# A change to a kernel

A Trainium2 kernel in raw Bass. Each change is traced through the code before it is run; then its result is given, and at the end why.

## The inputs

From the reference program:

~~~python
D_MODEL = 2048
BATCH = 1
SEQ = 256
DEPTH = 1
HEAD_DIM = 64
SCALE = HEAD_DIM ** -0.5
Q_BLOCK = 128
NORM_EPS = 1e-6
NEG = -1e30
TINY = 1e-30
DIL_GROUPS = ((128, 1), (512, 4), (2048, 16))
N_DIL_GROUPS = 3
A_HEADS = 8
A_WIDTH = A_HEADS * HEAD_DIM
B_HEADS = 16
B_KV_GROUPS = 2
B_HEADS_PER_GROUP = B_HEADS // B_KV_GROUPS
CMP_LEN = 32
CMP_STRIDE = 16
CMP_HIDDEN = 256
SEL_LEN = 64
SEL_TOPK = 16
SEL_LOCAL = 2
FORCED_SCORE = 1e6
WIN = 512
B_WIDTH = B_HEADS * HEAD_DIM
C_HEADS = 8
C_VDIM = 2 * HEAD_DIM
C_WIDTH = C_HEADS * C_VDIM
N_BUCKETS = 32
BIAS_MAX_DIST = 2048
N_BIAS_A = N_DIL_GROUPS * A_HEADS
N_BIAS_HEADS = N_BIAS_A + B_HEADS + C_HEADS
D_FF = 4 * D_MODEL
N_BRANCHES = 3
IN_SPLITS = (
    3 * N_DIL_GROUPS * A_HEADS * HEAD_DIM,
    B_HEADS * HEAD_DIM,
    6 * B_KV_GROUPS * HEAD_DIM,
    3 * B_HEADS,
    C_HEADS * 2 * HEAD_DIM,
    C_HEADS * 2 * HEAD_DIM,
    C_HEADS * C_VDIM,
    N_BRANCHES * D_MODEL,
)
IN_COLS = sum(IN_SPLITS)
def setup_inputs(seed: int = 0) -> dict:
    key = jax.random.key(seed)
    ks = jax.random.split(key, 24)
    f32 = jnp.float32
    L = DEPTH
    def w(k, shape, fan_in):
        return jax.random.normal(k, shape, f32) * fan_in ** -0.5
    def gain(k, shape):
        return 1.0 + 0.02 * jax.random.normal(k, shape, f32)
    return {
        "x": jax.random.normal(ks[0], (BATCH, SEQ, D_MODEL), f32),
        "rel_bias": 0.2 * jax.random.normal(ks[1], (N_BUCKETS, N_BIAS_HEADS), f32),
        "w_in": w(ks[2], (L, D_MODEL, IN_COLS), D_MODEL),
        "cmp_k_pos": 0.2 * jax.random.normal(ks[3], (L, CMP_LEN, HEAD_DIM), f32),
        "cmp_v_pos": 0.2 * jax.random.normal(ks[4], (L, CMP_LEN, HEAD_DIM), f32),
        "cmp_k_w1": w(ks[5], (L, CMP_LEN * HEAD_DIM, CMP_HIDDEN), CMP_LEN * HEAD_DIM),
        "cmp_k_w2": w(ks[6], (L, CMP_HIDDEN, HEAD_DIM), CMP_HIDDEN),
        "cmp_v_w1": w(ks[7], (L, CMP_LEN * HEAD_DIM, CMP_HIDDEN), CMP_LEN * HEAD_DIM),
        "cmp_v_w2": w(ks[8], (L, CMP_HIDDEN, HEAD_DIM), CMP_HIDDEN),
        "diff_lambda": 0.1 * jax.random.normal(ks[9], (L, 4, HEAD_DIM), f32),
        "diff_norm": gain(ks[10], (L, C_VDIM)),
        "w_branch_a": w(ks[11], (L, A_WIDTH, D_MODEL), A_WIDTH),
        "w_branch_b": w(ks[12], (L, B_WIDTH, D_MODEL), B_WIDTH),
        "w_branch_c": w(ks[13], (L, C_WIDTH, D_MODEL), C_WIDTH),
        "w_out": w(ks[14], (L, D_MODEL, D_MODEL), D_MODEL),
        "norm_mix_pre": gain(ks[15], (L, D_MODEL)),
        "norm_mix_post": gain(ks[16], (L, D_MODEL)),
        "norm_mlp_pre": gain(ks[17], (L, D_MODEL)),
        "norm_mlp_post": gain(ks[18], (L, D_MODEL)),
        "w_up": w(ks[19], (L, D_MODEL, D_FF), D_MODEL),
        "w_down": w(ks[20], (L, D_FF, D_MODEL), D_FF),
    }
def setup_inputs(seed=0):
    import zlib
    import numpy as np
    out = dict(_drawn_inputs(seed))
    spreads = {}
    factors = {'cmp_k_pos': 78.403,
     'diff_lambda': 3.712,
     'diff_norm': 3.6,
     'norm_mix_post': 10.626,
     'norm_mlp_pre': 36.152,
     'norm_mlp_post': 60.346,
     'cmp_v_pos': 2.842}
    for name, (base, spread) in spreads.items():
        noise = np.random.default_rng([zlib.crc32(name.encode()), seed]).standard_normal(out[name].shape)
        drawn = base * np.exp(spread * noise) if base else spread * noise
        out[name] = jnp.asarray(drawn.astype(out[name].dtype))
    for name, factor in factors.items():
        out[name] = (out[name] * factor).astype(out[name].dtype)
    return out
~~~

## The kernel

This version passes the check below. Parts that the changes do not touch are left out, as marked.

~~~python
import math
from collections import namedtuple
from contextlib import ExitStack
import concourse.bass as bass
from concourse import mybir
from concourse.alu_op_type import AluOpType as ALU
F32 = mybir.dt.float32
F32R = mybir.dt.float32r
ACT = mybir.ActivationFunctionType
AX = mybir.AxisListType.X
P = 128
D = 2048
SEQ = 256
HD = 64
DFF = 8192
KC = D // P
W = 512
UR = 2
RING = 4
LEAD = 3
EPS = 1e-6
# ... lines 22 to 25 left out
NCMP = 15
# ... lines 27 to 31 left out
B_LAST = 304
CH = KC // UR
ORDER = [("qk_a", 6, CH), ("v_a", 3, CH), ("q_b", 2, CH), ("kv_b", 2, CH), ("qk_c", 4, CH), ("v_c", 2, CH),
         ("gate", 12, CH), ("branch", 4, 10), ("out", 4, CH),
         ("up0", 8, CH), ("down0", 4, 16), ("up1", 8, CH), ("down1", 4, 16)]
U0, C0 = {}, {}
_u = _c0 = 0
# ... lines 39 to 45 stand in the diff
S_OF = {"branch": 0, "out": 2, "down1": 2, "gate": 2, "up0": 2, "up1": 2}
T_OF = {"v_a": 0, "v_c": 0, "gate": 0, "out": 0, "down0": 0, "down1": 0}
V0, S0, T0 = {}, {}, {}
# ... lines 49 to 56 stand in the diff
A_OUT = [18, 18, 24, 30, 30, 30, 37, 37, 43, 49, 49, 49]
A_EXP = [1, 2, 4]
def attention_pairs():
# ... lines 60 to 80 left out
    for p, slot in enumerate(slots):
# ... lines 82 to 94 left out
SLOTS = range(-3 * CH, NSLOT)
BR_PAIR = [1, 0, 2]
BLOCKS_AT = [92, 93, 97, 98, 102, 103, 107, 108]
# ... lines 98 to 104 stand in the diff
    return SLOT_BANKS[(2 * c + t) % 3]
def stage_steps(n):
    return 5 + sum(slot < n for slot in STAGE_T)
def pairs_transposed(n):
    return sum(pr.t < n for pr in PAIRS)
# ... lines 110 to 117 stand in the diff
MID_READY[0, 1] = ("mid_aside", 1)
class Pos:
    def __init__(self, k, per=0, i=0):
        self.k, self.per, self.i = k, per, i
    def __add__(self, n):
        return Pos(self.k + n, self.per, self.i)
    def count(self, n=0):
        if isinstance(self.i, int):
            return self.k + n + self.per * self.i
        return self.i * self.per + (self.k + n)
    def loads(self):
        r = 16 * (self.k // RING + 1)
        if isinstance(self.i, int):
            return r + 16 * (self.per // RING) * self.i
        return self.i * (16 * (self.per // RING)) + r
# ... lines 133 to 135 left out
def trunk(nc, x, rel_bias, w_in, cmp_k_pos, cmp_v_pos, cmp_k_w1, cmp_k_w2, cmp_v_w1, cmp_v_w2, diff_lambda,
# ... lines 137 to 143 left out
    def sem(name):
        if name not in sems:
            sems[name] = ctx.enter_context(nc.semaphore(name))
        return sems[name]
# ... lines 148 to 151 left out
    def put(region, name, shape, dt=F32, at=None):
        size = 4 * math.prod(shape[1:])
        off = marks[region] if at is None else regions[region][0] + at
        off = (off + 31) // 32 * 32
        assert off + size <= regions[region][0] + regions[region][1], (name, off + size)
        if at is None:
            marks[region] = off + size
        return nc.alloc_sbuf_tensor_at(name, shape, dt, offset=base + off)
    ident = put("small", "ident", [P, P])
    columns = put("small", "columns", [P, 64])
    ssq_parts = put("small", "ssq_parts", [P, 4, 2, 4])
    rstd_q = put("small", "rstd_q", [P, 2])
    rstd_half = put("small", "rstd_half", [P, 2])
    ssq = put("small", "ssq", [P, 4, 2])
    mean = put("small", "mean", [P, 4, 2])
    root = put("small", "root", [P, 4, 2])
# ... lines 168 to 173 stand in the diff
    coef = put("small", "coef", [P, 2, 2, 2])
    rsum = put("small", "rsum", [P, 2, 2])
    a_negmax = put("small", "a_negmax", [P, 2, 4, 3])
    a_sums = put("small", "a_sums", [P, 2, 4, 3])
    a_min = put("small", "a_min", [P, 2, 4])
# ... lines 179 to 182 left out
    c_mean = put("small", "c_mean", [P, 2, 8])
    c_root = put("small", "c_root", [P, 2, 8])
    c_rstd = put("small", "c_rstd", [P, 2, 8])
    c_gain = put("small", "c_gain", [P, 1])
    bmask = put("small", "bmask", [P, 2, NCMP])
# ... lines 188 to 194 stand in the diff
    h_hi = put("h", "h_hi", [P, KC, SEQ], F32R)
    h_lo = put("h", "h_lo", [P, KC, SEQ], F32R)
    q_a = put("u", "q_a", [P, 12, SEQ], at=0)
    k_a = put("u", "k_a", [P, 12, SEQ], at=12288)
# ... lines 199 to 206 left out
    q_b = put("u", "q_b", [P, 8, SEQ], at=53248)
# ... lines 208 to 214 left out
    u_hi = put("u", "u_hi", [P, 32, SEQ], F32R, at=0)
    u_lo = put("u", "u_lo", [P, 32, SEQ], F32R, at=32768)
# ... lines 217 to 219 left out
    bias = put("f", "bias", [P, 4, SEQ], at=20480)
# ... lines 221 to 228 left out
    c_square = put("f", "c_square", [P, 2, P], at=56832)
    hid_rows = put("f", "hid_rows", [P, 2, 256], at=20480)
    hid = put("f", "hid", [P, 3, 8 * NCMP], at=22528)
# ... lines 232 to 237 stand in the diff
    onehot = put("f", "onehot", [32, 512], at=1024)
    dmask = put("f", "dmask", [48, 512], at=3072)
    rel = put("f", "rel", [32, 48], at=5120)
# ... lines 241 to 246 left out
    mid = put("f", "mid", [P, 2, D], at=0)
    y = put("f", "y", [P, 2, D], at=16384)
    gain_row = put("f", "gain_row", [P, D], at=32768)
# ... lines 250 to 255 stand in the diff
    w_out_v = w_out.rearrange("l (c p) n -> p (l c) n", p=P)
    w_up_v = w_up.rearrange("l (c p) n -> p (l c) n", p=P)
    w_down_v = w_down.rearrange("l (c p) n -> p (l c) n", p=P)
    w_br_v = [w.rearrange("l (c p) n -> p (l c) n", p=P) for w in (w_branch_a, w_branch_b, w_branch_c)]
    BR_UNITS = [2, 4, 4]
# ... lines 261 to 287 left out
    def _(sp):
        def load(u, slot, view, kc, col, cols=W):
# ... lines 290 to 292 left out
        def chunk(u, view, kc, n, col, cols=W, s0=0):
            for j in range(n):
                load(u + j, (s0 + j) % RING, view, kc + UR * j, col, cols)
        def load_x(b, lo=0, hi=W, name="x_loaded"):
# ... lines 297 to 329 left out
            sp.wait_ge(sem("evac_s"), Pos(S0["gate"] + 2, 2, c).count())
# ... lines 331 to 343 left out
        for n in range(4):
            gates_at = {4: [(0, 2)] if n else [], 6: [] if n else [(0, 2)], 7: [(1, 0)], 9: [(1, 1)]}
            for b in range(3):
                for j in range(BR_UNITS[b]):
                    before = sum(BR_UNITS[:b]) + j
# ... lines 349 to 351 left out
                    if n == 0 and before == 3:
                        sp.wait_ge(sem("o_split_lo"), 10)
# ... lines 354 to 368 left out
        for h in range(2):
            with sp.Fori(0, 4) as i:
                up(h, i)
            with sp.Fori(0, 4) as i:
                down(h, i)
        stores = 0
        for t in range(2):
            for lo, hi in RESULT_COLS[t]:
# ... lines 377 to 383 stand in the diff
        def load(dst, src, name="const_loaded"):
            pool.dma_start(dst, src).then_inc(sem(name), 16)
# ... lines 386 to 393 left out
        pool.memset(blocks_t[:, :, :, 2 * NCMP:32], 0.0).then_inc(sem("blocks_zero"), 1)
        pool.wait_ge(sem("blocks_zero"), 1)
        pool.wait_ge(sem("table_stored"), 16)
        for p, pr in enumerate(PAIRS):
            for d in range(2):
                m = 2 * p + d
                wait(pool, sem("logits_ready"), m - 3)
                pool.dma_start(bias[:, m % 4, :], hankel[pr.row + pr.row_step * d]).then_inc(
                    sem(f"bias_loaded{m % 4}"), 16)
        def load_w1(v, i, slot):
            dst, src = ((w1k, cmp_k_w1), (w1v, cmp_v_w1))[v]
            pool.wait_ge(sem("unit_used"), XS + slot)
# ... lines 406 to 408 left out
        for v, i, slot in ((0, 2, 125), (1, 1, 127), (0, 0, 129), (0, 1, 131), (0, 3, 133), (1, 0, 135)):
            load_w1(v, i, slot)
        pool.wait_ge(sem("pv_done"), NPAIR)
        for v, i, slot in ((1, 2, 138), (1, 3, 140)):
            load_w1(v, i, slot)
        w2_k = cmp_k_w2.rearrange("l (c p) n -> p (l c) n", p=P)
# ... lines 415 to 421 stand in the diff
        pool.wait_ge(sem("gates_stored"), 16 * 12)
        pool.dma_start(gain_row[:, :], bass.AP(norm_mix_post.tensor, 0, [[0, P], [1, D]])).then_inc(sem("gain_loaded"), 16)
        pool.wait_ge(sem("merge_done"), 4)
        for t in range(2):
            pool.dma_start(mid[:, t, :], x[0, t * P:(t + 1) * P, :]).then_inc(sem("x_again"), 16)
        pool.wait_ge(sem("x_again"), 32)
        pool.wait_ge(sem("evac_v"), V0["up0"] - 2)
        pool.wait_ge(sem("rstd_steps1"), 6)
        pool.tensor_scalar(y[:, 0, W:2 * W], y[:, 0, W:2 * W], rstd[:, 1, 0:1], None, ALU.mult).then_inc(
            sem("mid_scaled"), 1)
        pool.wait_ge(sem("mid_scaled"), 1)
        pool.tensor_tensor(mid[:, 0, W:2 * W], y[:, 0, W:2 * W], mid[:, 0, W:2 * W], ALU.add).then_inc(sem("mid_aside"), 1)
        pool.wait_ge(sem("evac_v"), V0["up0"])
        pool.dma_start(gain_row[:, :], bass.AP(norm_mlp_post.tensor, 0, [[0, P], [1, D]])).then_inc(sem("gain_loaded"), 16)
    @block.tensor
    def _(pe):
        def unit(u, slot, hi, lo, kc, pair, cols=W, first=False, last=False, free=None):
            pe.wait_ge(sem("lo_ready"), u.count(1))
            for t in range(2):
                if free is not None:
                    for name, value in free[t]:
                        wait(pe, sem(name), value)
                acc = ps[:, 2 * pair + t, 0:cols]
                for k in range(UR):
                    tok = slice(t * P, (t + 1) * P)
                    a, b = first and k == 0, last and k == UR - 1
                    pe.matmul(acc, hi[:, kc + k, tok], w_hi[:, slot, k, 0:cols], start=a, stop=False)
                    pe.matmul(acc, hi[:, kc + k, tok], w_lo[:, slot, k, 0:cols], start=False, stop=False)
                    mm = pe.matmul(acc, lo[:, kc + k, tok], w_hi[:, slot, k, 0:cols], start=False, stop=b)
# ... lines 451 to 466 stand in the diff
            for j in range(first, n):
                if before and j in before:
                    before[j]()
                pe.wait_ge(sem("lo_ready"), (u + j).count(1))
# ... lines 471 to 479 stand in the diff
                    mm.then_inc(sem("unit_used"), 1)
        def transposed(t, source, ready):
# ... lines 482 to 485 left out
            for q in range(4):
                for h in range(2):
                    tr = pe.transpose(ps[:, T_BANK + q // 2, 256 * (q % 2) + P * h:256 * (q % 2) + P * h + P],
                                      source(q, h), ident[:, :])
            tr.then_inc(sem("transposed"), 1)
        def first_chunk(k, u, src, ready, free, also=None):
            def pair(g):
                ready(g)
                wait(pe, sem(f"h_lo{k}"), 2 * (g - 3))
                for c in range(2):
                    for t in range(2):
                        kc = 2 * g + c
                        tr = pe.transpose(ps[:, 2 + g % 4, 256 * c + P * t:256 * c + P * t + P],
                                          src[:, t, kc * P:(kc + 1) * P], ident[:, :])
                tr.then_inc(sem(f"h_t{k}"), 1)
# ... lines 501 to 520 left out
        def warm(n):
            for _ in range(n):
                pe.matmul(ps[:, 1, 0:64], filler[:, :], filler[:, 0:64], start=True, stop=True)
# ... lines 524 to 531 left out
        def ordered_unit(j, free, then=None):
# ... lines 533 to 552 left out
            mm.then_inc(sem("unit_used"), 1)
# ... lines 554 to 561 left out
        def tiles_out(t, slot, name, n, per=0, i=0):
            e, es = Pos(V0[name] + n, per, i), Pos(S0[name] + n, per, i)
            return lambda: transposed(t, stage_tiles(slot), [("evac_v", e.count()), ("evac_s", es.count())])
# ... lines 565 to 603 left out
                mm.then_inc(sem("unit_used"), 1)
            elif s == CH - 1:
                mm.then_inc(sem("half_done"), 1)
# ... lines 607 to 615 left out
                pe.wait_ge(sem("evac_v"), V0["v_a"])
                pe.wait_ge(sem("evac_s"), S0["v_a"])
# ... lines 618 to 620 left out
                pe.wait_ge(sem("evac_v"), V0["q_b"] + c + 1)
                pe.wait_ge(sem("evac_s"), S0["q_b"] + c + 1)
# ... lines 623 to 680 left out
        def compress_first(v):
# ... lines 682 to 686 left out
            for c in range(KC):
                strip = slice(32 * (c % 4), 32 * (c % 4) + 32)
                mm = pe.matmul(ps[strip, 2 + v, 0:256], blocks_t[:, v, c, :], (w1k, w1v)[v][:, c, :],
                               start=c < 4, stop=c >= KC - 4)
            mm.then_inc(sem("hidden_rows"), 1)
        def hidden_transposes():
            pe.wait_ge(sem("hidden_copied"), 1)
            for v in range(2):
                for hc in range(2):
                    at = P * (2 * v + hc)
                    tr = pe.transpose(ps[:, 2, at:at + P], hid_rows[:, v, hc * P:(hc + 1) * P], ident[:, :])
            tr.then_inc(sem("hidden_mm"), 1)
        def compress2():
# ... lines 700 to 704 left out
            for g in range(2):
                for hc in range(2):
                    mm = pe.matmul(ps[:, 3, 64 + 64 * g:128 + 64 * g],
                                   hid_v[:, hc, g, :, :].rearrange("p a n -> p (a n)"), w2v[:, hc, :],
                                   start=hc == 0, stop=hc == 1)
            mm.then_inc(sem("compressed_mm"), 1)
# ... lines 711 to 721 stand in the diff
            for n in range(8):
                q, t = n // 2, n % 2
                tr = pe.transpose(ps[:, 4 + n // 4, P * (n % 4):P * (n % 4) + P],
                                  cmp_p[:, t, 4 * q:4 * q + 4, :].rearrange("p a n -> p (a n)"), ident[:, :])
            tr.then_inc(sem("cmp_pt"), 1)
        def cmp_outputs():
            pe.wait_ge(sem("cmp_pt_copied"), 1)
            for h in range(8):
                q, e = h // 2, h % 2
                mm = pe.matmul(ps[:, 2 + h // 2, 256 * (h % 2):256 * (h % 2) + 256],
                               vc_diag[:, q // 2, 2 * e:2 * e + 2, :].rearrange("p a n -> p (a n)"),
                               cmp_pt[:, 2 * q:2 * q + 2, :].rearrange("p a n -> p (a n)"), start=True, stop=True)
            mm.then_inc(sem("cmp_pv"), 1)
        def output_transposes(j):
# ... lines 736 to 739 left out
            for c in range(2):
                for t in range(2):
                    tr = pe.transpose(ps[:, C_BANKS[j % 2], 256 * c + P * t:256 * c + P * t + P],
# ... lines 743 to 749 stand in the diff
            s = n % CH
            if s in (0, CH - 2):
                slot_half(n, 0)
# ... lines 753 to 767 left out
        for n in range(4):
            for b in range(3):
                before = sum(BR_UNITS[:b])
                t = Pos(T0["branch"] + n - 1)
                between = [] if (n == 0 or b != 1) else [
                    lambda t=t, n=n: transposed(t, lambda q, h: br_stage[:, (n - 1) % 2, h, q * P:(q + 1) * P],
                                                [("merge_done", n)])]
                chunk(Pos(U0["branch"] + 10 * n + before), BR_UNITS[b], o_hi, o_lo, BR_KC[b], BR_PAIR[b],
                      s0=(10 * n + before) % RING, between=between,
                      free=[[("evac_v", V0["branch"] + 2 * (3 * n + b - 3) + 1 + h if n else 0),
                             ("evac_s", S0["branch"] if n == 0 and b == 1 else 0)] for h in range(2)])
        def plain(name, i, n, hi, lo, between=(), before_last=None):
# ... lines 780 to 806 left out
        u3 = Pos(U0["out"] + 3 * CH)
        chunk(u3, 4, h_hi, h_lo, 0, 0, free=[[("evac_v", V0["out"] + 1 + t)] for t in range(2)], ends=False)
        half_pass(u3, CH, h_hi, h_lo, 0, 0, 4)
        half_pass(u3, CH, h_hi, h_lo, 0, 1, 4, {7: lambda: [mid_pair(0), mid_pair(1)]})
        def up_first():
            u = Pos(U0["up0"])
            for t in range(2):
                for j in range(4):
                    pe.wait_ge(sem("h_lo2"), 2 * (4 * t + j) + 2)
                    pe.wait_ge(sem("lo_ready"), (u + j).count(1))
                    for k in range(UR):
# ... lines 818 to 820 left out
                        mm = pe.matmul(ps[:, 6 + t, :], h_lo[:, kc, tok], w_hi[:, j, k, :], start=False, stop=False)
                    if t == 1:
                        mm.then_inc(sem("unit_used"), 1)
# ... lines 824 to 834 left out
        def up(name, i, between):
            for c in range(2):
                e = Pos(S0[name] + 2 * (c - 2), 4, i)
                free = [[("evac_s", e.count(1 + h))] for h in range(2)]
                if isinstance(i, int):
                    free = [[("evac_v", V0[name])], [("evac_s", S0[name])]] if c == 0 else None
# ... lines 841 to 843 left out
                chunk(Pos(U0[name] + CH * c, 2 * CH, i), CH, h_hi, h_lo, 0, c, free=free,
                      between=between if c == 0 else [up_tiles(name, 0, i)])
        for h in range(2):
            up(f"up{h}", 0, ())
            with pe.Fori(1, 4) as i:
# ... lines 849 to 860 stand in the diff
        def split(u, slot):
            if isinstance(u.count(), int) and u.count() >= UNITS:
                return
            act.wait_ge(sem(f"raw_loaded{slot}"), u.loads())
            wait(act, sem("unit_used"), u.count(1 - RING))
            act.activation(w_hi[:, slot, :, :], raw[:, slot, :, :], ACT.Copy).then_inc(sem("hi_ready"), 1)
        def chunk(u, n, s0=0, after=None, early=None):
            for j in range(n):
                if early and j == n - 1:
                    early()
                split(u + (j + LEAD), (s0 + j + LEAD) % RING)
                for f in (after or {}).get(j, ()):
                    f()
        def copy_out(dst, pair, e, scale=None):
            u_done, count = e
            act.wait_ge(sem("unit_used"), u_done)
            act.activation(dst, ps[:, 2 * pair + 1, 0:dst.shape[-1]], ACT.Copy,
                           scale=1.0 if scale is None else scale).then_inc(sem("evac_s"), 1)
        def t_out(t, dst):
            act.wait_ge(sem("transposed"), t.count(1))
            act.activation(dst, ps[:, T_BANK + 1, :].rearrange("p (a n) -> p a n", a=2), ACT.Copy).then_inc(
                sem("tevac_s"), 1)
        def t_split(t, dst, scale=1.0):
            act.wait_ge(sem("transposed"), t.count(1))
            act.activation(dst, ps[:, T_BANK:T_BANK + 2, :].rearrange("p b (a n) -> p (b a) n", a=2), ACT.Copy,
                           scale=scale).then_inc(sem("tevac_s"), 1)
        def square(k, t, b, src):
            return act.activation(squares[:, :], src, ACT.Square, accum_out=ssq_parts[:, k, t, b])
# ... lines 889 to 944 left out
            act.wait_ge(sem("unit_used"), XS + CH * (c + 1))
# ... lines 946 to 954 left out
            act.activation(dst, ps[:, slot_bank(c, 1), 0:cols], ACT.Copy, scale=scale).then_inc(sem("evac_s"), 1)
# ... lines 956 to 963 left out
                act.wait_ge(sem("half_done"), C0["gate"] + c + 1)
                wait(act, sem("gates_stored"), 16 * c)
            else:
                act.wait_ge(sem("unit_used"), U0["gate"] + CH * (c + 1))
            act.activation(stage[:, 0, h, :], ps[:, slot_bank(c + 10, h), :], ACT.Tanh, scale=rstd_half[:, h:h + 1]).then_inc(
                sem("evac_s"), 1)
# ... lines 970 to 999 left out
        def take(p):
# ... lines 1001 to 1004 left out
            if pr.kind == "a":
                act.wait_ge(sem("table_stored"), 16)
                act.activation(o_at[:, pr.out, :], src, ACT.Copy).then_inc(sem("o_taken"), 1)
            elif pr.kind == "b":
                act.activation(o_bt[:, pr.out - 4, :], src, ACT.Copy).then_inc(sem("o_taken"), 1)
# ... lines 1010 to 1017 left out
        def bgate_tanh():
            act.wait_ge(sem("bgate_steps"), 1)
            act.activation(head_gates[:, :, :, :], head_gates[:, :, :, :], ACT.Tanh, scale=0.5).then_inc(
                sem("bgate_tanh"), 1)
        def gelu_tanh():
            act.wait_ge(sem("gelu_steps"), 4)
            act.activation(hid[:, 2, :], hid[:, 1, :], ACT.Tanh, scale=math.sqrt(2.0 / math.pi)).then_inc(
                sem("gelu_tanh"), 1)
# ... lines 1026 to 1031 stand in the diff
        def o_split(q):
            if q < 2:
                act.wait_ge(sem("hidden_rows"), 2)
                act.activation(o_hi[:, 2 * q:2 * q + 2, :], o_at[:, 2 * q:2 * q + 2, :], ACT.Copy).then_inc(
                    sem("o_split_hi"), 1)
            elif q < 6:
# ... lines 1038 to 1040 left out
                act.activation(o_hi[:, 8 + 2 * q:10 + 2 * q, :], ps[:, C_BANKS[q % 2], :].rearrange("p (a n) -> p a n", a=2),
                               ACT.Copy, scale=c_gain[:, 0:1]).then_inc(sem("o_split_hi"), 1)
            else:
# ... lines 1044 to 1050 stand in the diff
            c, s = divmod(n, CH)
            if s == CH - 1 and c >= 10:
                gate_tanh(c - 10, 0)
            split(Pos(XS + n + LEAD), (s + LEAD) % RING)
# ... lines 1055 to 1078 left out
                        act.wait_ge(sem("half_done"), Pos(C0[name], 1, i).count(1))
                    else:
                        act.wait_ge(sem("unit_used"), Pos(U0[name], CH, i).count(CH))
                    src = ps[:, 2 * i + t, :]
                else:
                    act.wait_ge(sem("evac_v"), Pos(V0[name] + t + 1, 2, i).count())
                    src = y[:, t, bass.ds(i * W, W)]
                act.wait_ge(sem("evac_s"), Pos(S0[name] + t, 2, i).count())
                square(k, t, bass.ds(i, 1), src).then_inc(sem("evac_s"), 1)
# ... lines 1088 to 1097 left out
                act.wait_ge(sem("half_done"), C0["out"] + 4)
            else:
                act.wait_ge(sem("unit_used"), U0["up0"])
            act.wait_ge(sem("evac_s"), S0["up0"] - 2 + t)
            square(1, t, slice(3, 4), ps[:, t, :]).then_inc(sem("evac_s"), 1)
# ... lines 1103 to 1118 left out
        u3, u4 = Pos(U0["out"] + 3 * CH), Pos(U0["up0"])
# ... lines 1120 to 1157 left out
        def up(name, i, h):
            u, t = Pos(U0[name], 2 * CH, i), Pos(T0[name], 2, i)
            def relu(c):
                act.wait_ge(sem("half_done"), Pos(C0[name] + c + 1, 2, i).count())
                bank = 6 if name == "up0" and isinstance(i, int) and c == 0 else 2 * c
                act.activation(up_stage[:, c, 0, :], ps[:, bank, :], ACT.Relu, scale=rstd[:, 2, 0:1]).then_inc(sem("evac_s"), 1)
                act.wait_ge(sem("unit_used"), (u + CH * (c + 1)).count())
                act.activation(up_stage[:, c, 1, :], ps[:, bank + 1, :], ACT.Relu, scale=rstd[:, 2, 1:2]).then_inc(sem("evac_s"), 1)
# ... lines 1166 to 1171 left out
        def down(h, i):
# ... lines 1173 to 1175 left out
            if h == 0:
                act.wait_ge(sem("unit_used"), u.count(16))
                act.activation(y[:, 1, bass.ds(i * W, W)], ps[:, 1, :], ACT.Copy).then_inc(sem("evac_s"), 1)
            else:
                product_squares("down1", 3, i)
        for h in range(2):
            up(f"up{h}", 0, h)
# ... lines 1183 to 1199 stand in the diff
            if isinstance(u.count(), int) and u.count() >= UNITS:
                return
            dve.wait_ge(sem("hi_ready"), u.count(1))
            wait(dve, sem("unit_used"), u.count(1 - RING))
            dve.tensor_tensor(w_lo[:, slot, :, :], raw[:, slot, :, :], w_hi[:, slot, :, :].bitcast(F32),
                              ALU.subtract).then_inc(sem("lo_ready"), 1)
        def chunk(u, n, s0=0, after=None, early=None):
            for j in range(n):
                if early and j == n - 1:
                    early()
                split(u + (j + LEAD), (s0 + j + LEAD) % RING)
                for f in (after or {}).get(j, ()):
                    f()
        def copy_out(dst, pair, half_done, scale=None):
            dve.wait_ge(sem("half_done"), half_done)
            src = ps[:, 2 * pair, 0:dst.shape[-1]]
            if scale is None:
                dve.tensor_copy(dst, src).then_inc(sem("evac_v"), 1)
            else:
                dve.tensor_scalar(dst, src, scale, None, ALU.mult).then_inc(sem("evac_v"), 1)
# ... lines 1220 to 1222 left out
        def t_split(t, dst, hi):
            dve.wait_ge(sem("tevac_s"), t.count(1))
            dve.tensor_tensor(dst, ps[:, T_BANK:T_BANK + 2, :].rearrange("p b (a n) -> p (b a) n", a=2),
                              hi.bitcast(F32), ALU.subtract).then_inc(sem("tevac_v"), 1)
# ... lines 1227 to 1230 left out
        def chain(name, ops):
            s = sem(name)
            for op in ops:
                done[name] = done.get(name, 0) + 1
                op().then_inc(s, 1)
                dve.wait_ge(s, done[name])
# ... lines 1237 to 1308 left out
            dve.wait_ge(sem("half_done"), C0["q_b"] + c + 1)
# ... lines 1310 to 1318 left out
            dve.tensor_scalar(dst, ps[:, slot_bank(c, 0), 0:cols], scale, None, ALU.mult).then_inc(sem("evac_v"), 1)
# ... lines 1320 to 1325 left out
        def double(slot, cols, first, halves=(0, 1)):
# ... lines 1327 to 1334 left out
            dve.wait_ge(sem("evac_v"), V0["kv_b"] + 1)
            dve.wait_ge(sem("evac_s"), S0["kv_b"] + 1)
# ... lines 1337 to 1344 left out
            dve.wait_ge(sem("evac_v"), V0["kv_b"] + 2)
            dve.wait_ge(sem("evac_s"), S0["kv_b"] + 2)
# ... lines 1347 to 1352 left out
            dve.wait_ge(sem("bgate_tanh"), 1)
# ... lines 1354 to 1453 left out
        def gelu_second():
            dve.wait_ge(sem("gelu_tanh"), 1)
            h, e = hid[:, 0, :], hid[:, 2, :]
            dve.scalar_tensor_tensor(hid_k[:, :, :].rearrange("p a n -> p (a n)"), e[:, 0:60], 1.0, h[:, 0:60],
                                     ALU.add, ALU.mult).then_inc(sem("gelu_ready"), 1)
            dve.wait_ge(sem("cmp_zero"), 4)
            chain("gelu_steps", [lambda: dve.scalar_tensor_tensor(h[:, 60:120], e[:, 60:120], 1.0, h[:, 60:120],
                                                                  ALU.add, ALU.mult)])
            for g in range(2):
                dve.tensor_copy(hid_v[:, :, g, :, 0:NCMP], h[:, 60:120].rearrange(
                    "p (c g n) -> p c g n", c=2, g=2)[:, :, g, :].rearrange("p c (a n) -> p c a n", a=1)
                    .to_broadcast([P, 2, 4, NCMP])).then_inc(sem("gelu_ready"), 1)
        def compressed():
            dve.wait_ge(sem("compressed_mm"), 1)
            for q in range(4):
                part = slice(32 * q, 32 * q + 32)
                dve.tensor_scalar(vc_diag[part, :, q, :], ps[part, 3, 64:192].rearrange("p (g n) -> p g n", g=2), 0.5,
# ... lines 1471 to 1485 stand in the diff
            l4 = cmp_l[:, :, :, :].rearrange("p t h n -> p (t h) n")
            mx = m_max[:, :, :].rearrange("p t h -> p (t h)")
            chain("cmp_steps", [
                lambda: dve.tensor_reduce(mx, l4, AX, ALU.max),
# ... lines 1490 to 1492 left out
        def cmp_second():
            dve.wait_ge(sem("cmp_exp"), 1)
# ... lines 1495 to 1504 left out
        def cmp_third():
# ... lines 1506 to 1508 left out
        def cmp_fourth(js):
            dve.wait_ge(sem("cmp_pv"), 1)
            for j in js:
                o = o_bt[:, 2 * j:2 * j + 2, :].rearrange("p a n -> p (a n)")
                dve.tensor_tensor(o, ps[:, 2 + j, :], o, ALU.add).then_inc(sem("b_ready"), 1)
        def o_split(q):
# ... lines 1515 to 1523 left out
            else:
                dve.wait_ge(sem("b_ready"), q - 5)
                dve.tensor_tensor(o_lo[:, 2 * q - 8:2 * q - 6, :], o_bt[:, 2 * q - 12:2 * q - 10, :],
                                  o_hi[:, 2 * q - 8:2 * q - 6, :].bitcast(F32), ALU.subtract).then_inc(
# ... lines 1528 to 1535 stand in the diff
            dve_steps.setdefault(B0 + n, []).append(lambda q=q: o_split(q))
        for n in SLOTS:
# ... lines 1538 to 1567 left out
                    dve.wait_ge(sem("half_done"), C0["branch"] + 3 * n + b + 1)
                else:
                    dve.wait_ge(sem("unit_used"), U0["branch"] + 10 * n + sum(BR_UNITS[:b + 1]))
                dve.scalar_tensor_tensor(dst[:, h, :], gates_in[:, n % 2, b, h, :], 1.0, ps[:, 2 * BR_PAIR[b] + h, :], ALU.add,
                                         ALU.mult).then_inc(sem("evac_v"), 1)
            if b == 0:
                return
            dve.wait_ge(sem("evac_v"), V0["branch"] + 2 * (3 * n + b + 1))
# ... lines 1576 to 1592 left out
                dve.wait_ge(sem("evac_s"), Pos(S0["out"] + t + 1, 2, i).count())
                dve.tensor_tensor(y[:, t, bass.ds(i * W, W)], ps[:, 2 * i + t, :], gain_row[:, bass.ds(i * W, W)], ALU.mult
                                  ).then_inc(sem("evac_v"), 1)
# ... lines 1596 to 1607 left out
            dve.wait_ge(sem("evac_s"), S0["up0"] - 1 + t)
# ... lines 1609 to 1620 left out
            dve.wait_ge(sem("evac_s"), S0["up0"] - 1 + t)
            dve.tensor_tensor(y[:, t, 3 * W:4 * W], ps[:, t, :], gain_row[:, 3 * W:4 * W], ALU.mult).then_inc(
                sem("evac_v"), 1)
        def mid_part(t, b):
            dve.wait_ge(sem("evac_v"), V0["up0"] - 1 + t if b == 3 else V0["up0"] - 2)
# ... lines 1626 to 1637 left out
        u3, u4 = Pos(U0["out"] + 3 * CH), Pos(U0["up0"])
# ... lines 1639 to 1680 left out
            def square(c):
                dve.wait_ge(sem("evac_s"), es.count(2 * c + 2))
                dve.tensor_tensor(up_stage[:, c, :, :], up_stage[:, c, :, :], up_stage[:, c, :, :], ALU.mult).then_inc(
                    sem("evac_v"), 1)
# ... lines 1685 to 1691 left out
        def gained(i):
            dve.wait_ge(sem("evac_s"), Pos(S0["down1"] + 2, 2, i).count())
            part = y[:, :, bass.ds(i * W, W)]
            dve.tensor_tensor(part, part, gain_row[:, bass.ds(i * W, W)].rearrange("p (a n) -> p a n", a=1)
                              .to_broadcast([P, 2, W]), ALU.mult).then_inc(sem("gained"), 1)
        def down(h, i):
# ... lines 1698 to 1703 left out
            def evacuate(t):
# ... lines 1705 to 1707 left out
                if t == 0:
                    dve.wait_ge(sem("half_done"), Pos(C0["down1"], 1, i).count(1))
                else:
                    dve.wait_ge(sem("unit_used"), u.count(16))
                part = y[:, t, bass.ds(i * W, W)]
                dve.tensor_tensor(part, ps[:, t, :], part, ALU.add).then_inc(sem("evac_v"), 1)
# ... lines 1714 to 1716 left out
        for h in range(2):
            up(f"up{h}", 0)
            with dve.Fori(1, 4) as i:
                up(f"up{h}", i)
# ... lines 1721 to 1750 stand in the diff
                lambda: dve.scalar_tensor_tensor(c, b, 1.5, a, ALU.add, ALU.mult)])
            dve.wait_ge(sem("gained"), 4 + t)
            for lo, hi in RESULT_COLS[t]:
                src = y[:, t, lo:hi] if lo < 3 * W else last_y[:, t, lo - 3 * W:hi - 3 * W]
                dve.scalar_tensor_tensor(mid[:, t, lo:hi], src, c, mid[:, t, lo:hi], ALU.mult, ALU.add).then_inc(
# ... lines 1756 to 1792 left out
~~~

## The check

Each version is built for the chip and then run in the instruction-level simulator with its race detector on. The run must end, and the outputs must be finite and agree with the reference within bounds. A version can fail by a data race, a semaphore race, a deadlock, NaN or inf, wrong values, a read of memory that it has not written, or a refusal by the build. The simulator fills memory that was never written with NaN and refuses most reads of bytes that still belong to an earlier tile.

## Change 1, to the kernel above

~~~diff
--- before.py
+++ after.py
@@ -39,7 +39,7 @@
 for _n, _c, _k in ORDER:
     U0[_n], C0[_n] = _u, _c0
     _u += _c * _k
-    _c0 += 3 * _c if _n == "branch" else _c
+    _c0 += 3 * _c if _n == "branch" else _c - (_n == "down0")
 UNITS = _u
 UNITS_BEFORE_BRANCH = U0["branch"]
 V_OF = {"gate": 0, "branch": 6, "out": 2, "down1": 2}
@@ -49,8 +49,8 @@
 _v = _s = _t = 0
 for _n, _c, _k in ORDER:
     V0[_n], S0[_n], T0[_n] = _v, _s, _t
-    _v += _c * V_OF.get(_n, 1)
-    _s += _c * S_OF.get(_n, 1)
+    _v += _c * V_OF.get(_n, 1) - (_n == "down0")
+    _s += _c * S_OF.get(_n, 1) - (_n == "down0")
     _t += _c * T_OF.get(_n, 1)
 STORE_AT = 3
 Pair = namedtuple("Pair", "kind s t o q_tile k_tile row row_step out first last")
@@ -98,7 +98,7 @@
 B0 = 150
 C_AT = [2, 3, 4, 5]
 C_BANKS = [7, 5]
-SPLIT_AT = [2, 2, 3, 4, 5, 6, 16, 16, 17, 17]
+SPLIT_AT = [2, 2, 3, 4, 5, 6, 18, 18, 19, 19]
 SLOT_BANKS = [0, 1, 6]
 O_BANK = 7
 def slot_bank(c, t):
@@ -110,8 +110,9 @@
 def pairs_scored(n):
     return sum(pr.s < n for pr in PAIRS)
 FIRST = "first"
-RESULT_COLS = [[(W * b, W * b + W) for b in range(4)], [(0, W), (W, 2 * W), (2 * W, 3 * W), (3 * W, 3 * W + 256),
+RESULT_COLS = [[(W * b, W * b + W) for b in range(4)], [(W, 2 * W), (2 * W, 3 * W), (3 * W, 3 * W + 256),
                                                        (3 * W + 256, D)]]
+KEPT = 4
 MID_ORDER = [(0, 0), (0, 1), (1, 0), (1, 1), (0, 2), (1, 2), (0, 3), (1, 3)]
 MID_DVE = [tb for tb in MID_ORDER if tb != (0, 1)]
 MID_READY = {tb: ("mid_ready", n + 1) for n, tb in enumerate(MID_DVE)}
@@ -168,6 +169,8 @@
     inv = put("small", "inv", [P, 4, 2])
     newton = put("small", "newton", [P, 4, 2])
     rstd = put("small", "rstd", [P, 4, 2])
+    head = put("small", "head", [P, 2])
+    head2 = put("small", "head2", [P, 2])
     head_gates = put("small", "head_gates", [P, 2, 3, 16])
     negmax = put("small", "negmax", [P, 2, 8])
     sums = put("small", "sums", [P, 2, 8])
@@ -188,7 +191,7 @@
     m_max = put("small", "m_max", [P, 2, 16])
     m_sum = put("small", "m_sum", [P, 2, 16])
     m_coef = put("small", "m_coef", [P, 2, 16])
-    kc_diag = put("small", "kc_diag", [P, 2, 2, NCMP])
+    kc_diag = put("small", "kc_diag", [P, 2, 32])
     raw = put("ring", "raw", [P, RING, UR, W])
     w_hi = put("ring", "w_hi", [P, RING, UR, W], F32R)
     w_lo = put("ring", "w_lo", [P, RING, UR, W], F32R)
@@ -232,6 +235,7 @@
     hid_k = put("f", "hid_k", [P, 2, 2 * NCMP], at=23968)
     hid_v = put("f", "hid_v", [P, 2, 2, 4, 32], at=24576)
     cmp_l = put("f", "cmp_l", [P, 2, 16, NCMP], at=26624)
+    cmp_st = put("f", "cmp_st", [P, 2, SEQ], at=30720)
     cmp_p = put("f", "cmp_p", [P, 2, 16, 32], at=45056)
     cmp_pt = put("f", "cmp_pt", [P, 8, P], at=49152)
     rows64 = put("f", "rows64", [64, P], at=0)
@@ -250,6 +254,7 @@
     squares = put("f", "squares", [P, W], at=53248)
     up_stage = put("f", "up_stage", [P, 2, 2, W], at=40960)
     last_y = put("f", "last_y", [P, 2, W], at=49152)
+    rstd_diag = put("f", "rstd_diag", [P, P], at=55296)
     ps = ctx.enter_context(nc.psum_tensor("ps", [P, 8, 512], F32))
     T_BANK = 6
     w_in_v = w_in.rearrange("l (c p) n -> p (l c) n", p=P)
@@ -377,7 +382,7 @@
                 stores += 1
                 sp.wait_ge(sem("result_ready"), stores)
                 sp.dma_start(out[0, t * P:(t + 1) * P, lo:hi], mid[:, t, lo:hi]).then_inc(sem("stored"), 16)
-        sp.wait_ge(sem("stored"), stores * 16)
+        sp.wait_ge(sem("stored"), stores * 16 + 16)
     @block.gpsimd
     def _(pool):
         pool.wait_ge(sem("raw_loaded0"), 32)
@@ -415,7 +420,7 @@
         for a in range(2):
             pool.dma_start(w2k[:, :, a, :], w2_k).then_inc(sem("w2_loaded"), 16)
         pool.dma_start(w2v[:, :, :], cmp_v_w2.rearrange("l (c p) n -> p (l c) n", p=P)).then_inc(sem("w2_loaded"), 16)
-        pool.memset(kc_diag[:, :, :, :], 0.0).then_inc(sem("cmp_zero"), 1)
+        pool.memset(kc_diag[:, :, :], 0.0).then_inc(sem("cmp_zero"), 1)
         pool.memset(hid_v[:, :, :, :, :], 0.0).then_inc(sem("cmp_zero"), 1)
         pool.memset(vc_diag[:, :, :, :], 0.0).then_inc(sem("cmp_zero"), 1)
         pool.memset(cmp_p[:, :, :, :], 0.0).then_inc(sem("cmp_zero"), 1)
@@ -451,16 +456,16 @@
                 if last and t == 0:
                     mm.then_inc(sem("half_done"), 1)
             mm.then_inc(sem("unit_used"), 1)
-        def chunk(u, n, hi, lo, kc, pair, cols=W, s0=0, between=(), free=None, before_last=None, ends=True):
+        def chunk(u, n, hi, lo, kc, pair, cols=W, s0=0, between=(), free=None, before_last=None, ends=True, fresh=True):
             for j in range(n):
                 if before_last and j == n - 2:
                     before_last()
-                unit(u + j, (s0 + j) % RING, hi, lo, kc + UR * j, pair, cols, j == 0, ends and j == n - 1,
+                unit(u + j, (s0 + j) % RING, hi, lo, kc + UR * j, pair, cols, fresh and j == 0, ends and j == n - 1,
                      free if j == 0 else None)
                 if j == 1:
                     for f in between:
                         f()
-        def half_pass(u, n, hi, lo, kc, t, first=0, before=None, free=()):
+        def half_pass(u, n, hi, lo, kc, t, first=0, before=None, free=(), bank=0):
             for name, value in free:
                 wait(pe, sem(name), value)
             tok = slice(t * P, (t + 1) * P)
@@ -471,9 +476,9 @@
                 slot, c = (u + j).k % RING, kc + UR * j
                 for k in range(UR):
                     a, b = j == 0 and k == 0, j == n - 1 and k == UR - 1
-                    pe.matmul(ps[:, t, :], hi[:, c + k, tok], w_hi[:, slot, k, :], start=a, stop=False)
-                    pe.matmul(ps[:, t, :], hi[:, c + k, tok], w_lo[:, slot, k, :], start=False, stop=False)
-                    mm = pe.matmul(ps[:, t, :], lo[:, c + k, tok], w_hi[:, slot, k, :], start=False, stop=b)
+                    pe.matmul(ps[:, bank + t, :], hi[:, c + k, tok], w_hi[:, slot, k, :], start=a, stop=False)
+                    pe.matmul(ps[:, bank + t, :], hi[:, c + k, tok], w_lo[:, slot, k, :], start=False, stop=False)
+                    mm = pe.matmul(ps[:, bank + t, :], lo[:, c + k, tok], w_hi[:, slot, k, :], start=False, stop=b)
                 if t == 0 and j == n - 1:
                     mm.then_inc(sem("half_done"), 1)
                 if t == 1:
@@ -711,11 +716,17 @@
         def cmp_scores():
             pe.wait_ge(sem("compressed"), 1)
             pe.wait_ge(sem("o_split_lo"), 6)
+            for h in range(8):
+                strip = slice(32 * (h % 4), 32 * (h % 4) + 32)
+                mm = pe.matmul(ps[strip, 4, SEQ * (h // 4):SEQ * (h // 4) + SEQ], kc_diag[:, h // 4, :], q_b[:, h, :],
+                               start=True, stop=True)
+            mm.then_inc(sem("cmp_scores"), 1)
+        def cmp_rows():
+            pe.wait_ge(sem("cmp_copied"), 1)
             for t in range(2):
-                for h in range(8):
-                    mm = pe.matmul(ps[:, 4 + t, 2 * NCMP * h:2 * NCMP * (h + 1)], q_b[:, h, t * P:(t + 1) * P],
-                                   kc_diag[:, h // 4, :, :].rearrange("p a n -> p (a n)"), start=True, stop=True)
-            mm.then_inc(sem("cmp_scores"), 1)
+                for g in range(2):
+                    tr = pe.transpose(ps[:, 4 + t, P * g:P * g + P], cmp_st[:, g, t * P:t * P + P], ident[:, :])
+            tr.then_inc(sem("cmp_rows"), 1)
         def cmp_transposes():
             pe.wait_ge(sem("cmp_probs"), 1)
             pe.wait_ge(sem("o_split_lo"), 6)
@@ -743,7 +754,7 @@
                                       o_c[:, t, P * (2 * j + c):P * (2 * j + c + 1)], ident[:, :])
             tr.then_inc(sem("o_transposed"), 1)
         pe_steps = {0: [lambda: compress_first(0)], 1: [lambda: compress_first(1)], 4: [hidden_transposes],
-                    6: [compress2], 8: [cmp_scores], 12: [cmp_transposes], 14: [cmp_outputs]}
+                    6: [compress2], 8: [cmp_scores], 10: [cmp_rows], 14: [cmp_transposes], 16: [cmp_outputs]}
         for j, n in enumerate(C_AT):
             pe_steps.setdefault(n, []).append(lambda j=j: output_transposes(j))
         for n in SLOTS:
@@ -849,12 +860,20 @@
                 up(f"up{h}", i, [up_tiles(f"up{h}", -1, i)])
             plain(f"down{h}", 0, 16, u_hi, u_lo, [up_tiles(f"up{h}", -1, 4)],
                   before_last=lambda h=h: pe.wait_ge(sem("tevac_v"), T0[f"down{h}"]))
-            with pe.Fori(1, 4 - h) as i:
+            with pe.Fori(1, 3) as i:
                 plain(f"down{h}", i, 16, u_hi, u_lo)
+            if h == 0:
+                chunk(Pos(U0["down0"] + 48), 16, u_hi, u_lo, 0, KEPT // 2, ends=False)
         u3 = Pos(U0["down1"] + 48)
-        chunk(u3, 12, u_hi, u_lo, 0, 0, free=[[("evac_v", V0["down1"] + 5 + t)] for t in range(2)], ends=False)
-        half_pass(u3, 16, u_hi, u_lo, 0, 0, 12)
-        half_pass(u3, 16, u_hi, u_lo, 0, 1, 12)
+        chunk(u3, 12, u_hi, u_lo, 0, KEPT // 2, ends=False, fresh=False)
+        half_pass(u3, 16, u_hi, u_lo, 0, 0, 12, bank=KEPT)
+        half_pass(u3, 16, u_hi, u_lo, 0, 1, 12, bank=KEPT)
+        pe.wait_ge(sem("evac_v"), V0["down1"] + 6)
+        pe.wait_ge(sem("gained"), 3)
+        pe.matmul(ps[:, 0, :], ident[:, :], mid[:, 1, 0:W], start=True, stop=False)
+        warm(16)
+        pe.wait_ge(sem("diag_ready"), 1)
+        pe.matmul(ps[:, 0, :], rstd_diag[:, :], y[:, 1, 0:W], start=False, stop=True).then_inc(sem("aside_mm"), 1)
         pe.wait_ge(sem("unit_used"), UNITS)
     @block.scalar
     def _(act):
@@ -1026,6 +1045,10 @@
         def c_root_step():
             act.wait_ge(sem("c_steps"), 1)
             act.activation(c_root[:, :, :], c_mean[:, :, :], ACT.Sqrt).then_inc(sem("c_root"), 1)
+        def cmp_copy():
+            act.wait_ge(sem("cmp_scores"), 1)
+            act.activation(cmp_st[:, :, :], ps[:, 4, :].rearrange("p (g n) -> p g n", g=2), ACT.Copy).then_inc(
+                sem("cmp_copied"), 1)
         def cmp_exp():
             act.wait_ge(sem("cmp_steps"), 4)
             act.activation(cmp_l[:, :, :, :], cmp_l[:, :, :, :], ACT.Exp).then_inc(sem("cmp_exp"), 1)
@@ -1044,7 +1067,7 @@
                 act.wait_ge(sem("b_ready"), q - 5)
                 act.activation(o_hi[:, 2 * q - 8:2 * q - 6, :], o_bt[:, 2 * q - 12:2 * q - 10, :], ACT.Copy).then_inc(
                     sem("o_split_hi"), 1)
-        act_steps = {33: [bgate_tanh], 137: [c_root_step], B0 + 5: [gelu_tanh], B0 + 10: [cmp_exp]}
+        act_steps = {33: [bgate_tanh], 137: [c_root_step], B0 + 5: [gelu_tanh], B0 + 8: [cmp_copy], B0 + 12: [cmp_exp]}
         for q, n in enumerate(SPLIT_AT):
             act_steps.setdefault(B0 + n, []).append(lambda q=q: o_split(q))
         for n in SLOTS:
@@ -1183,17 +1206,30 @@
             with act.Fori(1, 4) as i:
                 up(f"up{h}", i, h)
             down(h, 0)
-            with act.Fori(1, 4 - h) as i:
+            with act.Fori(1, 3) as i:
                 down(h, i)
+            if h == 0:
+                chunk(Pos(U0["down0"] + 48), 16)
         u3 = Pos(U0["down1"] + 48)
         for j in range(13):
             split(u3 + (j + LEAD), (j + LEAD) % RING)
+        act.wait_ge(sem("head_ready"), 2)
         for t in range(2):
-            act.wait_ge(sem("evac_v"), V0["down1"] + 7 + t)
+            if t == 0:
+                act.wait_ge(sem("half_done"), C0["down1"] + 4)
+            else:
+                act.wait_ge(sem("unit_used"), UNITS)
             act.wait_ge(sem("evac_s"), S0["down1"] + 6 + t)
-            square(3, t, slice(3, 4), y[:, t, 3 * W:4 * W]).then_inc(sem("evac_s"), 1)
-            act.wait_ge(sem("rstd_steps3"), 6 * t + 2)
-            act.activation(root[:, 3, t:t + 1], mean[:, 3, t:t + 1], ACT.Sqrt).then_inc(sem("root3"), 1)
+            square(3, t, slice(3, 4), ps[:, KEPT + t, :]).then_inc(sem("evac_s"), 1)
+            act.wait_ge(sem("evac_s"), S0["down1"] + 7 + t)
+            act.activation(root[:, 3, t:t + 1], ssq_parts[:, 3, t, 3:4], ACT.Sqrt, bias=head[:, t:t + 1], scale=1.0 / D
+                           ).then_inc(sem("root3"), 1)
+        act.wait_ge(sem("rstd_steps3"), 8)
+        act.activation(rstd_diag[:, :], ident[:, :], ACT.Copy, scale=rstd[:, 3, 1:2]).then_inc(sem("diag_ready"), 1)
+        act.wait_ge(sem("aside_mm"), 1)
+        act.activation(mid[:, 1, 0:W], ps[:, 0, :], ACT.Copy).then_inc(sem("aside_ready"), 1)
+        act.wait_ge(sem("aside_ready"), 1)
+        act.dma_start(out[0, P:2 * P, 0:W], mid[:, 1, 0:W]).then_inc(sem("stored"), 16)
     @block.vector
     def _(dve):
         def split(u, slot):
@@ -1471,15 +1507,18 @@
                                   None, ALU.mult)
             for a in range(2):
                 part = slice(64 * a, 64 * a + 64)
-                last = dve.tensor_scalar(kc_diag[part, :, a, :], ps[part, 3, 0:30].rearrange("p (g n) -> p g n", g=2),
+                last = dve.tensor_scalar(kc_diag[part, :, NCMP * a:NCMP * a + NCMP], ps[part, 3, 0:30].rearrange("p (g n) -> p g n", g=2),
                                          0.5, None, ALU.mult)
             last.then_inc(sem("compressed"), 1)
         def cmp_first():
-            dve.wait_ge(sem("cmp_scores"), 1)
+            dve.wait_ge(sem("cmp_rows"), 1)
             for t in range(2):
-                last = dve.tensor_tensor(
-                    cmp_l[:, t, :, :], ps[:, 4 + t, 0:16 * NCMP].rearrange("p (h n) -> p h n", h=16),
-                    bmask[:, t, :].rearrange("p (a n) -> p a n", a=1).to_broadcast([P, 16, NCMP]), ALU.add)
+                heads = ps[:, 4 + t, 0:SEQ].rearrange("p (h m) -> p h m", m=32)
+                for a in range(2):
+                    last = dve.tensor_tensor(
+                        cmp_l[:, t, :, :].rearrange("p (h a) n -> p a h n", a=2)[:, a, :, :],
+                        heads[:, :, NCMP * a:NCMP * a + NCMP],
+                        bmask[:, t, :].rearrange("p (a n) -> p a n", a=1).to_broadcast([P, 8, NCMP]), ALU.add)
             last.then_inc(sem("cmp_steps"), 1)
             dve.wait_ge(sem("cmp_steps"), 1)
             done["cmp_steps"] = 1
@@ -1528,8 +1567,8 @@
                     sem("o_split_lo"), 1)
         dve_steps = {25: [double_first], 26: [double_next], 29: [double_third], 30: [v_b_first], 32: [double_second], 34: [bgate_second], 136: [c_first], 138: [c_second],
                      B0 + 2: [hidden_copy], B0 + 4: [gelu_first], B0 + 5: [gelu_second], B0 + 7: [compressed],
-                     B0 + 9: [cmp_first], B0 + 11: [cmp_second], B0 + 13: [cmp_third],
-                     B0 + 15: [lambda: cmp_fourth((0, 1))], B0 + 16: [lambda: cmp_fourth((2, 3))]}
+                     B0 + 11: [cmp_first], B0 + 13: [cmp_second], B0 + 15: [cmp_third],
+                     B0 + 17: [lambda: cmp_fourth((0, 1))], B0 + 18: [lambda: cmp_fourth((2, 3))]}
         for i, n in enumerate(BLOCKS_AT):
             dve_steps.setdefault(n, []).append(lambda i=i: block_part(i))
         for q, n in enumerate(SPLIT_AT):
@@ -1721,30 +1760,30 @@
             down(h, 0)
             if h == 1:
                 dve.wait_ge(sem("gain_loaded"), 32)
-            with dve.Fori(1, 4 - h) as i:
+            with dve.Fori(1, 3) as i:
                 down(h, i)
+            if h == 0:
+                chunk(Pos(U0["down0"] + 48), 16)
         u3 = Pos(U0["down1"] + 48)
         for j in range(13):
             split(u3 + (j + LEAD), (j + LEAD) % RING)
             if j == 3:
                 gained(2)
         dve.wait_ge(sem("gained"), 3)
+        dve.wait_ge(sem("evac_s"), S0["down1"] + 6)
+        chain("rstd_steps3", [
+            lambda: dve.tensor_reduce(ssq[:, 3, :], ssq_parts[:, 3, :, 0:3], AX, ALU.add),
+            lambda: dve.tensor_scalar(head2[:, :], ssq[:, 3, :], -0.5 / D, -0.5 * EPS, ALU.mult, ALU.add)])
+        dve.tensor_scalar(head[:, :], ssq[:, 3, :], 1.0 / D, EPS, ALU.mult, ALU.add).then_inc(sem("head_ready"), 2)
         for t in range(2):
-            if t == 0:
-                dve.wait_ge(sem("half_done"), C0["down1"] + 4)
-            else:
-                dve.wait_ge(sem("unit_used"), UNITS)
-            part = y[:, t, 3 * W:4 * W]
-            dve.tensor_tensor(part, ps[:, t, :], part, ALU.add).then_inc(sem("evac_v"), 1)
-            dve.wait_ge(sem("evac_v"), V0["down1"] + 7 + t)
-            dve.tensor_tensor(last_y[:, t, :], part, gain_row[:, 3 * W:4 * W], ALU.mult).then_inc(sem("gained"), 1)
             dve.wait_ge(sem("evac_s"), S0["down1"] + 7 + t)
-            a, b, c, n, q = (v[:, 3, t:t + 1] for v in (inv, newton, rstd, mean, ssq))
-            chain("rstd_steps3", [
-                lambda: dve.tensor_reduce(q, ssq_parts[:, 3, t, :], AX, ALU.add),
-                lambda: dve.tensor_scalar(n, q, 1.0 / D, EPS, ALU.mult, ALU.add),
-                lambda: dve.tensor_scalar(b, n, -0.5, None, ALU.mult)])
+            dve.tensor_tensor(last_y[:, t, :], ps[:, KEPT + t, :], gain_row[:, 3 * W:4 * W], ALU.mult).then_inc(
+                sem("gained"), 1)
+            a, b, c = (v[:, 3, t:t + 1] for v in (inv, newton, rstd))
+            dve.tensor_scalar(b, ssq_parts[:, 3, t, 3:4], -0.5 / D, head2[:, t:t + 1], ALU.mult, ALU.add).then_inc(
+                sem("newton_ready"), 1)
             dve.wait_ge(sem("root3"), t + 1)
+            dve.wait_ge(sem("newton_ready"), t + 1)
             chain("rstd_steps3", [
                 lambda: dve.reciprocal(a, root[:, 3, t:t + 1]),
                 lambda: dve.scalar_tensor_tensor(b, a, a, b, ALU.mult, ALU.mult),
~~~

### Trace

1. Hunks in order.
- `C0`, `V0`, `S0`: `down0` counts one fewer `half_done`, `evac_v`, `evac_s`.
- `SPLIT_AT` tail moves to 18, 18, 19, 19.
- `RESULT_COLS[1]` loses `(0, W)`; `KEPT = 4`.
- New `head`, `head2`, `cmp_st` (at 30720), `rstd_diag` (at 55296); `kc_diag` becomes `[P, 2, 32]`.
- SP waits `stored >= stores * 16 + 16`; the memset is reshaped.
- `chunk` gains `fresh`, `half_pass` gains `bank`.
- `cmp_scores` writes strips of bank 4; new `cmp_rows` transposes into banks 4, 5; `pe_steps` shift.
- PE tail: block 3 of `down0` stays open in banks 4, 5; two extra matmuls into bank 0.
- ACT: `cmp_copy`, shifted steps, new tail with `rstd_diag` and a store.
- DVE: `compressed`, `cmp_first`, shifted steps, new tail.

2. Counts. In `down0` the loops run i = 0, 1, 2 with evacuation, then a bare `chunk`. PE has `ends=False`, so `last` is never true: 3 `half_done`. ACT gives 3 `evac_s`. The constants give 4 - 1 = 3 each, which agrees. In `down1`, three `plain` calls plus `half_pass` t = 0 give `C0["down1"] + 4`, the value ACT waits for. `unit_used` still rises once per unit. The DVE lines for h = 0 in `down` are left out.

3. Is the open group in banks 4, 5 disturbed? `pair = 2` gives `ps[:, 4 + t]`, started at j = 0 of the `down0` chunk. In between, `up1` uses pairs c = 0, 1 (banks 0 to 3), transposes use `T_BANK` 6, 7, and the printed readers of `down1` blocks take `ps[:, t, :]`, banks 0, 1. `fresh=False` gives `start=False`; `half_pass` begins at j = 12, so `a` is false. The Trainium skill, PSUM page, says a starting matmul clears bits only in its own bank, so the sum survives. The new chunk has no `free`: last printed readers of banks 4, 5 are `ps[:, 2 * i + t]` for i = 2 of `out`, and PE has since waited `evac_v >= V0["out"] + 1 + t` and later `h_lo2`, with `first_chunk` using banks `2 + g % 4` under lines partly left out. All lie before the end of `up0`, whose results PE awaited through `tevac_v`.

4. `up1` bank reuse. For i = 0, c = 0 PE waits `evac_v >= V0["up1"]`, `evac_s >= S0["up1"]`, now the third `down0` evacuation: the last reader of banks 0, 1. Consistent.

5. `cmp_scores`. h = 0: partitions 0:32, columns 0:256; h = 5: 32:64, 256:512; h = 7: 96:128, 256:512. lhsT is `[128, 32]`, output 32 partitions on a quadrant start. Each is a closed group, so the second start clears bits, not data. Columns 30, 31 of `kc_diag` come from the memset; DVE waited `cmp_zero >= 4` in `gelu_second` before `compressed`. Bank 4 is fully written before `cmp_copy`.

6. `cmp_rows` overwrites bank 4 after `cmp_copied >= 1`, which follows ACT's read. Bank 5 (`C_BANKS`) was freed by `o_split_lo >= 6`. Transposed column of bank 4 + t is 128g + 32(h % 4) + 15a + n = 32h + 15a + n, matching `heads[:, :, NCMP * a:...]`; destination index 2h + a equals the old layout. `cmp_l` ends at 26624 + 1920 = 28544; `cmp_st` spans 30720 to 32768. Other tenants of those bytes, the printed `y` apart, sit in left-out lines.

7. Slot order, for a cycle. PE 8 scores, ACT 8 copy, PE 10 rows, DVE 11, ACT 12 exp, DVE 13, PE 14, DVE 15, PE 16, DVE 17, 18, splits 18, 19. The only same-slot pair is PE 8 and ACT 8, with `LEAD = 3` splits ahead. `b_ready` 1, 2 come at 17 and 3, 4 at 18; q = 6, 7 need 1, 2 and q = 8, 9 need 3, 4. The slot count is 31 chunks x 8 = 248, less an offset left out; B0 + 19 = 169 is plausible since `c - 10` indexes 12 gate chunks (slots to 175).

8. Tail on DVE. `evac_s >= S0["down1"] + 6` covers the squares of blocks 0 to 2 for both halves. `chain` gives `rstd_steps3` 1, 2; `head` reads `ssq` after wait 1. Loop t = 0 gives 3 to 5, t = 1 gives 6 to 8, so ACT's `rstd_steps3 >= 8` marks `rstd[:, 3, 1]` written. `head_ready` is incremented by 2 in one `then_inc`; the Trainium skill, front page, lists compute semaphores as incrementing by 1. Whether the builder refuses 2 is not shown, so this stays an open risk.

9. Banks 4, 5 readers. ACT squares bank 4 after `half_done` (+4), raising `evac_s` to S0 + 7; DVE reads bank 4 after that value. PE meanwhile writes bank 5 only. For t = 1, ACT waits `unit_used >= UNITS`, square gives S0 + 8, DVE follows. ACT's Sqrt reads `ssq_parts` after its own wait on S0 + 7 + t. Root is sqrt(part/D + head), `b` is -0.5 x mean: same values as before. `b` is written, then `newton_ready` is awaited before its read.

10. Aside matmuls. Bank 0 was last read by DVE at i = 2, t = 0 (`evac_v` V0 + 5) and PE waits V0 + 6. `product_squares("down1")` reads `y` or PSUM by a left-out condition; the old code squared `y` after the add, which fits the `else` branch. If so, no ACT reader of bank 0 remains. `y[:, 1, 0:W]` is scaled by `gained(0)`, covered by `gained >= 3`. `mid[:, 1, 0:W]` was written long before and read through `mid_ready` waits. `warm(16)` writes bank 1 with its own starts; bank 0 bits remain, and DVE's read of bank 1 ended at V0 + 6. `warm` reads `filler`, declared in left-out lines; if it aliases region `f` it holds finite data into an unread bank, though stale-tile ownership cannot be judged. Result: mid + diag(rstd) x y, fp32 operands on both sides.

11. `rstd_diag` spans 55296 to 55808, right after `squares` (53248 + 2048), and is written by ACT before `diag_ready`. ACT copies bank 0 after `aside_mm`, waits `aside_ready`, then stores `out[0, 128:256, 0:512]`, which no SP store covers now. DVE no longer touches `mid[:, 1, 0:W]`.

12. `stored`. Stores: 4 + 4 = 8, wait 144 = 9 x 16, the full total, so any arrival order means all landed. `result_ready` counts follow the same list on both sides. `gained` reaches 4 and 5 from `last_y`.

13. Removed waits. DVE's `half_done`/`unit_used` waits are replaced through `evac_s`; the removed `evac_v` 7, 8 increments have no printed waiter left.

14. Forecast. No printed line yields a certain fault. The riskiest new access is the PE write to bank 0 and its read of `y[:, 1, 0:W]`, closed by `pe.wait_ge(sem("evac_v"), V0["down1"] + 6)` and `pe.wait_ge(sem("gained"), 3)`. Open risks are the increment of 2, `filler` and `cmp_st` aliasing. A pass is expected.

Verdict before the run: it passes the check (chance of passing: 66 in 100).

### Result

The version read memory that it had not written, or went out of bounds.

~~~text
RuntimeError: Attempt to read data for sbuf tensor filler_101 (id: 58) accessed memory that's potentially conflicting with
  - u_lo_107 (line 160, 
~~~

## Trying a fix

The message refuses a read of `filler_101` (id 58) because its bytes conflict with `u_lo_107`; the rest is cut after "line 160". That line is likely the `return nc.alloc_sbuf_tensor_at` of `put`, so it marks the allocation. `filler` is the operand of `warm`. Its placement is left out, but the message shows that it shares bytes with `u_lo`, which covers 32768 to 65536 of region `u` and has been filled for both `down` passes. The added `warm(16)` runs after them, so `filler` is dead. Step 10 guessed region `f` and finite data. A repair needs spacer matmuls with a live, finite operand. `ident` lies in `small` and is read just before and by the later `rstd_diag`. Changing `warm` itself could make its earlier callers read `ident` too soon. No other printed tail operand lies in region `u`.

~~~diff
--- before.py
+++ after.py
@@ -872,5 +872,6 @@
         pe.wait_ge(sem("gained"), 3)
         pe.matmul(ps[:, 0, :], ident[:, :], mid[:, 1, 0:W], start=True, stop=False)
-        warm(16)
+        for _ in range(16):
+            pe.matmul(ps[:, 1, 0:64], ident[:, :], ident[:, 0:64], start=True, stop=True)
         pe.wait_ge(sem("diag_ready"), 1)
         pe.matmul(ps[:, 0, :], rstd_diag[:, :], y[:, 1, 0:W], start=False, stop=True).then_inc(sem("aside_mm"), 1)
~~~

The sixteen spacer matmuls now read only `ident`, whose bytes `put` reserves in `small` and which PE has long used. They still write bank 1, whose last DVE read is covered by `V0["down1"] + 6`, and leave the open group in bank 0 alone. No count or space total changes. What remains is a second fault behind the first, in the `rstd_diag` product, the ACT store or the other new waits, none of which the message has confirmed. Chance of passing: 82 in 100.

The patched version passed the check.

The run confirms that nothing else in the change fails the check; the patched version was not run on a chip. The patch removes the refused read and keeps the sixteen spacers. By the printed code their product is discarded either way, so the patch only quiets the check and changes no output. "No other printed tail operand lies in region `u`" is false: the `down1` matmuls of the tail read `u_hi` and `u_lo`, which own their bytes there. That earlier callers of `warm` might read `ident` too soon is a guess at left-out lines.

## Why change 1 failed

The deciding rule comes from the check: most reads under one tensor's name of bytes that belong to another are refused, here a matmul's even though the product is discarded. `warm` also stands in the passing kernel, where its calls, left out, likely run before `u_lo` is first written.

By the printed code only the checker objects (not run on a chip). The product lands in bank 1, which no printed line reads afterwards. The Trainium skill, "PSUM — Partial Sum Buffer", says a starting matmul clears the written bits of its own bank only, so the open group in bank 0 is untouched.

The trace in hindsight. Step 10 reached the place: "`warm` reads `filler`, declared in left-out lines; if it aliases region `f` it holds finite data into an unread bank". Region `f` was a guess. The allocation of `filler` is left out, so the overlap is known only from the message, but the printed code did show heavy reuse of fixed offsets (`q_a` and `u_hi` both `at=0` in "u") and a call near the end of the PE stream. Step 14 listed `filler` as open, yet named the bank 0 write as the riskiest access and forecast a pass.

Step 3 cites `evac_v >= V0["out"] + 1 + t` as freeing banks 4, 5. That value covers block 0; the i = 2 readers give `V0["out"] + 5 + t`.

Step 7 calls PE 8 and ACT 8 the only same-slot pair. That is false: `gelu_tanh` on ACT and `gelu_second` on DVE both stand at `B0 + 5`, and ACT and DVE run their `o_split` steps in the same slots, 18 and 19 among them.

The other open risks, the `head_ready` increment of 2 and `cmp_st`, remain in the patched version, which passed. That pass settles nothing about the chip.

To carry over. When a change calls an existing helper at a later point of the kernel, check whether each tensor it reads still owns its bytes there. In a kernel that overlays tensors at fixed offsets, the simulator refuses most reads of bytes that by then belong to another tensor, even a matmul's whose result is discarded.
